# A change to a kernel

A Trainium2 kernel in raw Bass. Each change is traced through the code before it is run; then its result is given, and at the end why.

## The inputs

From the reference program:

~~~python
D_MODEL = 1024
BATCH = 1
SEQ = 256
DEPTH = 1
D_MIX = D_MODEL
ATTN_WIDTH = D_MIX // 2
CONV_WIDTH = D_MIX - ATTN_WIDTH
N_HEADS = 8
HEAD_DIM = ATTN_WIDTH // N_HEADS
CONV_KERNEL = 31
MOBA_BLOCK = 256
MOBA_TOPK = 3
Q_CHUNK = 64
ROPE_THETA = 10000.0
D_FF = -(-8 * D_MODEL // (3 * 256)) * 256
EPS = 1e-6
D_IN = 3 * ATTN_WIDTH + 2 * CONV_WIDTH
DEPTH_2 = 2
CHUNK = 64
Q_BLOCK = 128
N_MIXERS = 2
N_HEADS_2 = 16
HEAD_DIM_2 = 64
D_ATT = N_HEADS_2 * HEAD_DIM_2
SSM_GROUP = 16
D_SSM = D_MODEL
N_GROUPS = D_SSM // SSM_GROUP
STATE = 64
_FF_RAW = -(-8 * D_MODEL // 3)
D_FF_2 = -(-_FF_RAW // 256) * 256
N_FOX = (DEPTH_2 + 1) // 2
N_S5 = DEPTH_2 // 2
DT_MIN = 1e-3
DT_MAX = 1e-1
_drawn_inputs = setup_inputs
def setup_inputs(seed=0):
    out = dict(first_inputs(seed))
    for name, value in second_inputs(seed + 1).items():
        if name != "x":
            out[name + "_2"] = value
    return out
def setup_inputs(seed=0):
    import zlib
    import numpy as np
    out = dict(_drawn_inputs(seed))
    spreads = {}
    factors = {'norm1_g': 3.243,
     'glu_b': 3.31,
     'q_norm_g': 8.0,
     'k_norm_g': 8.0,
     'conv_ln_g': 3.288,
     'conv_ln_b': 3.356,
     'norm2_g': 2.704,
     'fox_q_gain_2': 4.9,
     'fox_k_gain_2': 4.862,
     's5_lam_re_2': 200.0,
     'mix_post_gain_2': 12.055,
     'ffn_pre_gain_2': 7.476,
     'ffn_post_gain_2': 42.208,
     's5_log_dt_2': 54.784,
     's5_lam_im_2': 50.032,
     's5_b_re_2': 64.0,
     's5_b_im_2': 64.0,
     's5_c_re_2': 64.0,
     's5_c_im_2': 64.0}
    for name, (base, spread) in spreads.items():
        noise = np.random.default_rng([zlib.crc32(name.encode()), seed]).standard_normal(out[name].shape)
        drawn = base * np.exp(spread * noise) if base else spread * noise
        out[name] = jnp.asarray(drawn.astype(out[name].dtype))
    for name, factor in factors.items():
        out[name] = (out[name] * factor).astype(out[name].dtype)
    return out
~~~

## The kernel

This version passes the check below. Parts that the changes do not touch are left out, as marked.

~~~python
import math
from contextlib import ExitStack
import numpy as np
import concourse.bass as bass
from concourse import mybir
F32 = mybir.dt.float32
F32R = mybir.dt.float32r
BF16 = mybir.dt.bfloat16
ACT = mybir.ActivationFunctionType
ALU = mybir.AluOpType
AX = mybir.AxisListType
P = 128
TOK = 256
RT = TOK // P
D = 1024
KT = D // P
# ... lines 17 to 19 left out
EPS = 1e-6
HD = 64
H1 = 8
H2 = 16
# ... lines 24 to 30 stand in the diff
NCH = TOK // T
GB = 4
NBLK = NG // GB
UNIT = 2048
# ... lines 35 to 37 left out
class Program:
    def __init__(self, nc, ctx, io):
        self.nc, self.ctx, self.io = nc, ctx, io
        self.sems = {}
# ... lines 42 to 51 stand in the diff
                 "pm1", "f3", "pf1"), 1),
        "rstd": (("n1", "q", "k", "ln", "f1", "fp", "blk0", "blk1", "blk2", "blk3", "pm0", "f2", "pf0", "s",
                  "pm1", "f3", "pf1"), 1),
        "x_ready": (("f1", "fp", "pm0", "pf0", "pm1", "pf1"), 2),
# ... lines 56 to 73 left out
    def sem(self, name):
        shared, _ = self.resolve(name)
        if shared not in self.sems:
            self.sems[shared] = self.ctx.enter_context(self.nc.semaphore(shared))
        return self.sems[shared]
    def past(self, name, value):
        return self.sem(name), self.resolve(name)[1] + value
    def plan_units(self):
        io = self.io
        self.units = []
        self.first = {}
        def rows_by(w, cols, width):
            return w[:, cols:cols + width].rearrange("(k p) c -> p k c", p=P)
        def feature_pairs(name, w, c0, n):
            self.first[name] = len(self.units)
            for i in range(n):
                self.units.append((rows_by(w, c0 + 256 * i, 256), 8))
        def half_k(name, w, c0, blocks):
            self.first[name] = len(self.units)
            for b in range(blocks):
                for hk in range(2):
                    v = w[hk * 512:(hk + 1) * 512, c0 + 512 * b:c0 + 512 * b + 512]
                    self.units.append((v.rearrange("(k p) c -> p k c", p=P), 4))
        def k_pairs(name, w, n):
            self.first[name] = len(self.units)
            for i in range(n):
                self.units.append((w[i * 256:(i + 1) * 256, :].rearrange("(k p) c -> p k c", p=P), 2))
# ... lines 101 to 112 left out
        ffn("f1", io["w_gate"][0], io["w_up"][0], io["w_down"][0])
        fox = io["fox_w_in_2"][0]
        for name, c0 in (("fox", D), ("q0", 0), ("v0", 2 * D), ("k1", D + 512), ("q1", 512), ("v1", 2 * D + 512),
                         ("g0", 3 * D), ("g1", 3 * D + 512)):
# ... lines 117 to 124 stand in the diff
        nc, ctx = self.nc, self.ctx
        end = nc.sbuf_usable_end
        cur = (nc.sbuf_base + 63) // 64 * 64
        def at(name, shape, dt, offset):
            return nc.alloc_sbuf_tensor_at(name, shape, dt, offset=offset)
# ... lines 130 to 135 left out
        self.where = {}
        self.x = fixed("x_res", [P, RT, D], F32)
        self.nat = fixed("nat", [P, RT, D], F32)
        self.actH = fixed("actH", [P, KT, TOK], F32R)
        self.actL = fixed("actL", [P, KT, TOK], F32R)
# ... lines 141 to 143 left out
        self.gb = [fixed(f"postgain{i}", [P, D], F32) for i in range(2)]
# ... lines 145 to 147 left out
        self.swap = fixed("swap", [P, P], F32)
# ... lines 149 to 151 left out
        self.vec, self.taps = self.vectors[:, 0:VCOLS], self.vectors[:, VCOLS:]
# ... lines 153 to 162 left out
        R0 = cur
# ... lines 164 to 204 left out
        self.qn, self.kn = pen("qn", [P, RT, AW]), pen("kn", [P, RT, AW])
# ... lines 206 to 235 left out
        self.RTab = pen("RTab", [P, NG, P])
        self.OTab = pen("OTab", [P, NG, P])
        self.Uall = pen("Uall", [P, 16, 4, NCH])
        self.CT, self.ST = pen("CT", [P, NG, NCH]), pen("ST", [P, NG, NCH])
# ... lines 240 to 261 stand in the diff
    def load_unit(self, sp, n0, view, it=0):
        n = n0 + 4 * it
        if n0 >= RAW:
            sp.wait_ge(self.lo_done, n - RAW + 1)
        k = view.shape[1]
        dst = self.wraw[:, n0 % RAW, :].rearrange("p (k c) -> p k c", k=k)
        sp.dma_start(dst, view).then_inc(self.landed[n0 % RAW], 16)
    def split_high(self, act, n0, it=0):
        n = n0 + 4 * it
        act.wait_ge(self.landed[n0 % RAW], 16 * (n0 // RAW + 1) + 16 * it)
        if n0 >= RING:
            act.wait_ge(self.used, n - RING + 1)
        act.activation(self.whi[:, n0 % RING, :], self.wraw[:, n0 % RAW, :], ACT.Copy).then_inc(self.hi_done, 1)
    def split_low(self, dve, n0, it=0):
        n = n0 + 4 * it
# ... lines 277 to 295 stand in the diff
            pe.wait_ge(self.lo_done, n0 + 1)
        s = n0 % RING
        ka = 4 * half + k
        if ready is not None:
            pe.wait_ge(*self.past(ready, ka + 1))
        wh, wl = self.whi[:, s, k * 512:(k + 1) * 512], self.wlo[:, s, k * 512:(k + 1) * 512]
        for r in range(RT):
            out = self.ps[:, banks[r], :]
            xh, xl = self.actH[:, ka, r * P:(r + 1) * P], self.actL[:, ka, r * P:(r + 1) * P]
            pe.matmul(out, xh, wh, start=(ka == 0), stop=False)
            pe.matmul(out, xh, wl, start=False, stop=False)
            last = pe.matmul(out, xl, wh, start=False, stop=(ka == KT - 1))
        if k == 3:
            last.then_inc(self.used, 1)
# ... lines 310 to 321 stand in the diff
                     for t in (self.whi, self.wlo)]
                st, sp_ = k0 + k == 0, k0 + k == kn - 1
                for c in range(2):
                    pe.matmul(self.ps[:, base + 2 * r + c, :], h, w[0][c], start=st, stop=False)
                for c in range(2):
                    pe.matmul(self.ps[:, base + 2 * r + c, :], h, w[1][c], start=False, stop=False)
                for c in range(2):
                    last = pe.matmul(self.ps[:, base + 2 * r + c, :], l, w[0][c], start=False, stop=sp_)
        last.then_inc(self.used, 1)
# ... lines 331 to 333 left out
    def pe_turn(self, pe, st, banks, n=KT, natural_ready=None):
        tp = self.sem(st + "_transposed")
        for kt in range(n):
            if kt >= len(banks):
                pe.wait_ge(*self.past(st + "_act_ready", kt - len(banks) + 1))
            for r in range(RT):
                if kt == 0:
                    pe.wait_ge(*self.past(st + "_nat_ready", r + 1))
                last = pe.transpose(self.tp_spot(kt, banks)[:, r * P:(r + 1) * P],
                                    self.nat[:, r, kt * P:(kt + 1) * P], self.ident[:])
            last.then_inc(tp, 1)
    def act_turn(self, act, st, banks, n=KT, gain=None):
        for kt in range(n):
            act.wait_ge(*self.past(st + "_transposed", kt + 1))
            g = 1.0 if gain is None else self.vec[:, gain + kt:gain + kt + 1]
            act.activation(self.actH[:, kt, :], self.tp_spot(kt, banks), ACT.Copy, scale=g)\
               .then_inc(self.sem(st + "_high_ready"), 1)
    def dve_turn(self, dve, st, banks, n=KT, gain=None):
        for kt in range(n):
            dve.wait_ge(*self.past(st + "_high_ready", kt + 1))
            hi = self.actH[:, kt, :].bitcast(F32)
            if gain is None:
                i = dve.tensor_tensor(self.actL[:, kt, :], self.tp_spot(kt, banks), hi, ALU.subtract)
            else:
                i = dve.scalar_tensor_tensor(self.actL[:, kt, :], self.tp_spot(kt, banks),
                                             self.vec[:, gain + kt:gain + kt + 1], hi, ALU.mult, ALU.subtract)
            i.then_inc(self.sem(st + "_act_ready"), 1)
    def act_squares(self, act, st, src, ready=None, values=None):
# ... lines 362 to 378 left out
    def acc_row(self, base, r):
        return self.ps[:, base + 2 * r:base + 2 * r + 2, :]
# ... lines 381 to 394 left out
    def pe_pair(self, pe, st, n0, a, f0, it=0, f_step=0, ready=None):
# ... lines 396 to 402 left out
    def act_pair(self, act, st, n0, a, f0, it=0, f_step=0):
# ... lines 404 to 414 left out
    def dve_pair(self, dve, st, n0, a, f0, it=0, f_step=0):
# ... lines 416 to 438 left out
    def pe_ffn(self, pe, st, a, prep=False):
        n = self.first[st + ".up"]
        act_ready = st + "_act_ready"
# ... lines 442 to 445 left out
        base = self.ffn_banks(a)[2]
# ... lines 447 to 470 left out
    def pool_prep(self, pool, b0, it=0, step=0):
# ... lines 472 to 494 left out
    def pe_prep(self, pe, a, b0, it=0, step=0):
# ... lines 496 to 509 left out
    def act_prep(self, act, a, b0, it=0, step=0):
# ... lines 511 to 528 left out
    def pe_attention(self, pe, st, heads, qt, kt, v, p, pt, sb, tb, o_at, between=None):
        h0, h1 = heads
        def scores(h):
# ... lines 532 to 534 left out
            for r in range(RT):
# ... lines 536 to 538 left out
                last = pe.matmul(self.ps[:, b, c0 + nk - P:c0 + nk], self.identb[:], self.maskb[:],
                                 start=False, stop=True)
            last.then_inc(self.sem(st + "_scores"), 1)
        def turn(h):
# ... lines 543 to 545 left out
            for i in range(3):
                last = pe.transpose(self.ps[:, tb[h % 2], i * P:(i + 1) * P], p[:, h % 2, i * P:(i + 1) * P],
                                    self.ident[:])
            last.then_inc(self.sem(st + "_turned"), 1)
        def values(h):
            pe.wait_ge(*self.past(st + "_pt", h + 1))
            for r in range(RT):
                for k in range(r + 1):
                    i = r + k
                    last = pe.matmul(o_at(r, h), pt[:, h % 2, i * P:(i + 1) * P],
# ... lines 556 to 596 left out
    def pe_heads(self, pe, st, src, heads, ready, value, banks, first_fill):
        pe.wait_ge(*self.past(ready, value))
        w = src.shape[-1]
        for f in range((heads[1] - heads[0]) // 2):
# ... lines 601 to 603 left out
            for i in range(2):
                for r in range(RT):
                    c = (2 * i + r) * P
                    last = pe.transpose(self.ps[0:w, banks[n % 2], c:c + P], src[:, r, heads[0] + 2 * f + i, :],
# ... lines 608 to 619 left out
        self.eng, self.sem, self.n = eng, sem, 0
    def step(self, ins):
        ins.then_inc(self.sem, 1)
        self.n += 1
        return self.n
    def wait(self, n=None):
# ... lines 626 to 636 left out
        c.step(pool.affine_select(out=t, in_=t, compare_op=op, fill=fill, base=base,
                                  pattern=[[step, t.shape[-1]]], channel_multiplier=mult))
# ... lines 639 to 658 left out
def powers(c, pool, tr, ti, base, tmp1, tmp2, count):
# ... lines 660 to 665 left out
    while n < count - 1:
        k = min(n, count - 1 - n)
        b = [t[:, :, n:n + 1].to_broadcast([P, NG, k]) for t in (tr, ti)]
# ... lines 669 to 674 stand in the diff
PI_C = float(np.float32(TWO_PI - PI_A - PI_B))
ROUND = 12582912.0
def pool_s5_scalars(m, c, pool):
# ... lines 678 to 695 left out
    tt(s["den"], s["den"], s["m1"], ALU.add).then_inc(m.sem("den"), 1)
# ... lines 697 to 745 left out
def pool_s5_phases(m, c, pool):
# ... lines 747 to 760 left out
    powers(c, pool, m.CT, m.ST, (cr, ci), m.ctmp1, m.ctmp2, NCH)
    c(pool.tensor_scalar(m.ST[64:128, :, :], m.ST[64:128, :, :], -1.0, None, ALU.mult))
    c.step(pool.memset(m.D0[:, :, 0:1], 0.0))
# ... lines 764 to 770 stand in the diff
def build(nc, io, out):
    with ExitStack() as ctx:
        m = Program(nc, ctx, io)
        sem, ps, first = m.sem, m.ps, m.first
# ... lines 775 to 807 left out
        def _(pool):
# ... lines 809 to 813 left out
            for i in range(2):
                for r in range(RT):
                    g = m.qkg[:, i, :]
                    c.step(pool.tensor_tensor(m.ropeg[:, i, r, 0, :], m.rope[:, r, 0, :], g, ALU.mult))
                    for h in range(2):
                        a, b = slice(32 * h, 32 * h + 32), slice(32 - 32 * h, 64 - 32 * h)
                        last = pool.tensor_tensor(m.ropeg[:, i, r, 1, a], m.rope[:, r, 1, a], m.qkg[:, i, b],
# ... lines 821 to 828 left out
            def conv(k0, k1):
                acc = m.cacc[:, 2, :]
                for k in range(k0, k1):
# ... lines 832 to 838 left out
                    else:
                        pool.tensor_tensor(acc, acc, m.ctmp[:], ALU.add).then_inc(sem("conv_pool"), 1)
# ... lines 841 to 873 left out
            for j in range(4):
                pool.wait_ge(*m.past("vs_done", j + 1))
                g = slice(16 * j, 16 * j + 16)
                pool.tensor_tensor(m.V[:, g, :], m.V[:, g, :], m.CT[:, g, :], ALU.mult).then_inc(sem("vc"), 1)
            for j in range(4):
# ... lines 879 to 888 stand in the diff
        @block.tensor
        def _(pe):
            idn = m.ident
# ... lines 892 to 895 left out
            for name, banks in (("q", (4, 5)), ("k", (6, 7)), ("v", (0, 1))):
                if name == "v":
                    pe.wait_ge(*m.past("glu", 4))
# ... lines 899 to 905 left out
            def conv_and_norm(i):
                h, part = divmod(i, 3)
                if h < 4:
                    for k in range(TAPG * h + 3 * part, min(TAPG * h + 3 * part + 3, TAPG * h + TAPG, TAPS)):
                        if k % TAPG == 0:
                            pe.wait_ge(*m.past("dtaps_ready", h + 1))
                        last = pe.matmul(ps[:, 2, 0:TOK], m.dtaps[:, k % (2 * TAPG), :], m.hpad[:, 3, k:k + TOK],
                                         start=(k == 0), stop=(k == TAPS - 1))
                    if part == 2:
                        last.then_inc(sem("conv_tensor"), 1)
                elif (h, part) == (5, 0):
                    pe.wait_ge(*m.past("conv_done", 1))
                    pe.wait_ge(*m.past("conv_pool", 1))
                    for j in range(4):
                        last = pe.matmul(ps[:, 3, 0:TOK], m.ones[:], m.cacc[:, j, :], start=(j == 0), stop=(j == 3))
                    last.then_inc(sem("ln_sum"), 1)
                elif (h, part) == (7, 0):
                    pe.wait_ge(*m.past("ln_sq", 1))
                    for r in range(RT):
                        for j in range(4):
                            last = pe.matmul(ps[:, 3, r:r + 1], m.csq[:, j, r * P:(r + 1) * P], m.ones[:, 0:1],
                                             start=(j == 0), stop=(j == 3))
                    last.then_inc(sem("ln_second"), 1)
# ... lines 929 to 932 left out
            ao = (("ao_act_ready", 1),)
# ... lines 934 to 945 left out
            for r in range(RT):
                for k in range(KT):
                    xh, xl = m.actH[:, k, r * P:(r + 1) * P], m.actL[:, k, r * P:(r + 1) * P]
# ... lines 949 to 951 left out
                    last = pe.matmul(o, xl, m.wfH[:, k, :], start=False, stop=(k == KT - 1))
# ... lines 953 to 995 left out
            for i in range(4):
                m.mm_k_pair(pe, first["o2"] + i, 4, m.actH, m.actL, 2 * i, KT,
                            (("fo_act_ready", 2 * i + 1),))
# ... lines 999 to 1012 stand in the diff
            pe.wait_ge(*m.past("u_out_a", 2))
            pe.wait_ge(*m.past("u_out_d", 2))
# ... lines 1015 to 1021 stand in the diff
                pe.wait_ge(*m.past(ready, value))
                pe.matmul(ps[:, bank, :], m.swap[:],
# ... lines 1024 to 1048 stand in the diff
        def _(act):
            s5 = {k: v[:] for k, v in m.small.items()}
            for t, name in ((m.vectors, "vectors"), (m.lamdt, "lamdt")):
                act.dma_start(t[:], io[name]).then_inc(sem(name + "_in"), 16)
# ... lines 1053 to 1062 left out
            act.dma_start(m.rope[:], io["rope"]).then_inc(sem("qk_in"), 16)
            act.dma_start(m.Bri[:], io["s5_b"]).then_inc(sem("b_in"), 16)
            act.dma_start(m.C12[:], io["s5_c"]).then_inc(sem("c_in"), 16)
# ... lines 1066 to 1070 left out
            for j in range(4):
                act.wait_ge(m.used, first["u"] + 3 + j // 2)
                act.activation(m.csig[:, j, :], ps[:, 2 + j // 2, (j % 2) * TOK:(j % 2 + 1) * TOK], ACT.Sigmoid,
                               bias=m.vec[:, GLUB + 4 + j:GLUB + 5 + j]).then_inc(sem("sig"), 1)
# ... lines 1075 to 1077 left out
            def head_squares(st, banks, unit, sq):
                act.wait_ge(m.used, unit)
                for r in range(RT):
                    act.activation(sq[:, r, :], ps[:, banks[r], :], ACT.Square).then_inc(sem(st + "_sq"), 1)
            act.wait_ge(*m.past("glu", 4))
# ... lines 1083 to 1139 left out
            act.dma_start(m.gb[0][:], io["mix_post_gain_2"][0:1, :].to_broadcast([P, D])).then_inc(sem("gain0_in"), 16)
            act.dma_start(m.gb[1][:], io["ffn_post_gain_2"][0:1, :].to_broadcast([P, D])).then_inc(sem("gain1_in"), 16)
# ... lines 1142 to 1151 left out
            def block_out(i, banks):
                act.wait_ge(m.used, n + 2 * i + 2)
                half = i // 3 if i < 6 else i - 6
                for r in range(RT):
                    b = ps[:, banks[r], :]
                    if i < 6 and i % 3 < 2:
                        t = (m.ka, m.qa)[i % 3]
                        act.activation(t[:, r, 8 * half:8 * half + 8, 0:HD], b.rearrange("p (h d) -> p h d", d=HD),
                                       ACT.Copy).then_inc(sem("fox_out"), 1)
# ... lines 1161 to 1191 left out
            act.wait_ge(m.used, n + 4)
            m.act_squares(act, "pm0", lambda r: m.acc_row(4, r))
            m.act_squares(act, "f2", lambda r: m.x[:, r, :], "pm0_x_ready", (1, 2))
            act.dma_start(m.gb[0][:], io["mix_post_gain_2"][1:2, :].to_broadcast([P, D])).then_inc(sem("gain0_in"), 16)
            m.act_turn(act, "f2", (0, 1, 2, 3), gain=FFNPRE)
            m.split_high(act, n + 5)
            m.act_ffn(act, "f2", 4)
            n = first["s"]
            act.wait_ge(m.used, n)
            m.act_squares(act, "pf0", lambda r: m.acc_row(0, r))
# ... lines 1202 to 1276 stand in the diff
            m.act_squares(act, "f3", lambda r: m.x[:, r, :], "pm1_x_ready", (1, 2))
            m.act_turn(act, "f3", (0, 1, 2, 3), gain=FFNPRE + 8)
            m.split_high(act, n + 5)
            m.act_ffn(act, "f3", 4)
            act.wait_ge(m.used, len(m.units))
            m.act_squares(act, "pf1", lambda r: m.acc_row(0, r))
        @block.vector
        def _(dve):
# ... lines 1285 to 1292 left out
            for j in range(4):
                dve.wait_ge(*m.past("sig", j + 1))
                dve.scalar_tensor_tensor(m.hpad[:, j, TAPS - 1:], ps[:, j // 2, (j % 2) * TOK:(j % 2 + 1) * TOK],
                                         m.vec[:, GLUB + j:GLUB + j + 1], m.csig[:, j, :], ALU.add, ALU.mult)\
                   .then_inc(sem("glu"), 1)
# ... lines 1298 to 1303 left out
            def conv(count):
                for _ in range(min(count, len(taps_left))):
# ... lines 1306 to 1308 left out
                    if k == 0:
                        if j == 0:
                            dve.wait_ge(*m.past("glu", 4))
# ... lines 1312 to 1474 left out
            for r in range(RT):
# ... lines 1476 to 1478 left out
                dve.tensor_tensor(t, t, m.ga[:, r, 512:D], ALU.mult).then_inc(sem("fo_nat_ready"), 1)
# ... lines 1480 to 1486 left out
            m.split_low(dve, n + 5)
            m.dve_ffn(dve, "f2", 4)
            m.dve_postnorm(dve, "pf0", 0, m.gb[1], "gain1_in", 16)
# ... lines 1490 to 1520 stand in the diff
                dve.tensor_tensor_scan(flat(m.W[:, grp[j], :]), flat(m.D0[:, grp[j], :]), flat(m.V[:, grp[j], :]), 0.0,
                                       ALU.mult, ALU.add).then_inc(sem("scanned"), 1)
            dve.wait_ge(*m.past("scanned", 4))
# ... lines 1524 to 1552 stand in the diff
            m.dve_turn(dve, "f3", (0, 1, 2, 3), gain=FFNPRE + 8)
            m.split_low(dve, n + 5)
# ... lines 1555 to 1561 stand in the diff
    inv = np.float32(10000.0) ** (-np.arange(0, HD, 2, dtype=np.float32) / np.float32(HD))
    ang = pos[:, None] * inv[None, :]
    cos, sin = np.cos(ang), np.sin(ang)
    table = np.stack([np.concatenate([cos, cos], 1), np.concatenate([-sin, sin], 1)], 1).astype(np.float32)
    return table.reshape(RT, P, 2, HD).transpose(1, 0, 2, 3)
def lay_out(inputs):
    a = {name: np.asarray(inputs[name]) for name in inputs}
# ... lines 1569 to 1576 stand in the diff
    arrays["lamdt"] = np.stack([twice(a["s5_lam_re_2"][0].T), twice(a["s5_lam_im_2"][0].T),
                                np.broadcast_to(a["s5_log_dt_2"], (P, NG))], 1)
    arrays["head_gains"] = np.concatenate([a[n].reshape(1, HD) for n in ("q_norm_g", "k_norm_g", "fox_q_gain_2",
# ... lines 1580 to 1584 left out
def kernel(**inputs):
# ... lines 1586 to 1589 left out
    io = {name: nc.dram_tensor(f"in_{name}", a.shape, mybir.dt.from_np(a.dtype), kind="ExternalInput").ap()
# ... lines 1591 to 1595 left out
~~~

## The check

Each version is built for the chip and then run in the instruction-level simulator with its race detector on. The run must end, and the outputs must be finite and agree with the reference within bounds. A version can fail by a data race, a semaphore race, a deadlock, NaN or inf, wrong values, a read of memory that it has not written, or a refusal by the build. The simulator fills memory that was never written with NaN and refuses most reads of bytes that still belong to an earlier tile.

## Change 1, to the kernel above

~~~diff
--- before.py
+++ after.py
@@ -24,7 +24,7 @@
 AW = H1 * HD
 TAPS = 31
 TAPG = 8
-VCOLS = 72
+VCOLS = 80
 NG = 64
 SC = 16
 T = 8
@@ -42,10 +42,10 @@
         self.plan_units()
         self.place()
     KINDS = {
-        "nat_ready": (("n1", "ao", "f1", "fp", "fo", "f2", "s", "yg", "yo", "f3"), 2),
-        "transposed": (("n1", "ao", "f1", "fp", "fo", "f2", "s", "yg", "yo", "f3"), 8),
-        "high_ready": (("n1", "ao", "f1", "fp", "fo", "f2", "s", "yg", "yo", "f3"), 8),
-        "act_ready": (("n1", "ao", "f1", "fp", "fo", "f2", "s", "yg", "yo", "f3"), 8),
+        "nat_ready": (("n1", "ao", "f1", "fp", "fo", "f2", "s", "f3"), 2),
+        "transposed": (("n1", "ao", "f1", "fp", "fo", "f2", "s", "f3"), 8),
+        "high_ready": (("n1", "ao", "f1", "fp", "fo", "f2", "s", "yg", "f3"), 8),
+        "act_ready": (("n1", "ao", "f1", "fp", "fo", "f2", "s", "yg", "f3"), 8),
         "squares": (("n1", "f1", "fp", "pm0", "f2", "pf0", "s", "pm1", "f3", "pf1"), 2),
         "head_sums": (("q", "k", "ln", "blk0", "blk1", "blk2", "blk3"), 1),
         "var": (("n1", "q", "k", "ln", "f1", "fp", "blk0", "blk1", "blk2", "blk3", "pm0", "f2", "pf0", "s",
@@ -117,8 +117,8 @@
             half_k(name, fox, c0, 1)
         k_pairs("o2", io["fox_w_out_2"][0], 4)
         ffn("f2", io["ffn_w_gate_2"][0], io["ffn_w_up_2"][0], io["ffn_w_down_2"][0])
-        half_k("s", io["s5_w_in_2"][0], 0, 2)
-        k_pairs("glu", io["s5_w_glu_2"][0], 4)
+        feature_pairs("s", io["s5_w_in_2"][0], 0, 4)
+        feature_pairs("glu", io["s5_w_glu_2"][0], 0, 4)
         k_pairs("o3", io["s5_w_out_2"][0], 4)
         ffn("f3", io["ffn_w_gate_2"][1], io["ffn_w_up_2"][1], io["ffn_w_down_2"][1])
     def place(self):
@@ -240,22 +240,21 @@
         d0 = pen.cur
         self.D0 = pen("D0", [P, NG, NCH])
         self.X33 = at("X33", [P, NG, NCH + 1], F32, d0)
-        self.dsk = self.gb[1]
+        self.uT = self.nat[:].rearrange("p h (t j c) -> p h t j c", t=T, j=4)
         self.TTab = at("TTab", [P, NG, P], F32, R0)
-        self.sgl = at("sgl", [P, RT, D], F32, R0)
+        self.sgT, self.yoT = (at(n, [P, KT, TOK], F32, R0 + 8192 * i) for i, n in enumerate(("sgT", "yoT")))
+        self.yoH, self.yoL = (at(n, [P, KT, TOK], F32R, R0 + 8192 * i) for i, n in ((2, "yoH"), (3, "yoL")))
+        self.ygT = at("ygT", [P, KT, TOK], F32, self.where["Uall"])
         self.V = at("Vst", [P, NG, NCH], F32, self.where["actH"])
         self.W = at("Wst", [P, NG, NCH], F32, self.where["actL"])
-        self.Un = at("Un", [P, T, 16, SC], F32, self.where["actH"])
         self.Ur = at("Ur", [P, 16, T, SC], F32, self.where["actL"])
-        self.Ysb = at("Ysb", [P, T, 16, SC], F32, self.where["actH"])
-        self.ud = at("ud", [P, RT, D], F32, self.where["actL"])
+        self.Ysb = at("Ysb", [P, T, 16, SC], F32, self.where["CT"])
         self.ctmp1 = at("ctmp1", [P, NG, 16], F32, self.where["Uall"])
         self.ctmp2 = at("ctmp2", [P, NG, 16], F32, self.where["Uall"] + 4096)
         self.ps = ctx.enter_context(nc.psum_tensor("ps", [P, 8, 512], F32))
         dr = lambda n, s: nc.dram_tensor(n, s, F32, kind="Internal").ap()
         self.Rd, self.Od = dr("R_dram", [P, NG, P]), dr("O_dram", [P, NG, P])
         self.Kd = dr("K_dram", [SC, NG, 2 * P])
-        self.ud_d, self.yd_d = dr("u_dram", [TOK, D]), dr("y_dram", [TOK, D])
         s = self.sem
         self.landed = [s(f"raw_landed{i}") for i in range(RAW)]
         self.hi_done, self.lo_done, self.used = s("hi_done"), s("lo_done"), s("unit_used")
@@ -277,19 +276,19 @@
         dve.wait_ge(self.hi_done, n + 1)
         dve.tensor_tensor(self.wlo[:, n0 % RING, :], self.wraw[:, n0 % RAW, :],
                           self.whi[:, n0 % RING, :].bitcast(F32), ALU.subtract).then_inc(self.lo_done, 1)
-    def mm_features(self, pe, n0, bank, it=0, ready=None):
+    def mm_features(self, pe, n0, bank, it=0, ready=None, order=range(KT)):
         pe.wait_ge(self.lo_done, n0 + 4 * it + 1)
         s = n0 % RING
         for f in range(2):
             out = self.ps[:, bank, f * TOK:(f + 1) * TOK]
-            for k in range(KT):
+            for i, k in enumerate(order):
                 if ready is not None and f == 0:
-                    pe.wait_ge(*self.past(ready, k + 1))
+                    pe.wait_ge(*self.past(ready, i + 1))
                 c = k * 256 + f * P
                 wh, wl = self.whi[:, s, c:c + P], self.wlo[:, s, c:c + P]
-                pe.matmul(out, wh, self.actH[:, k, :], start=(k == 0), stop=False)
+                pe.matmul(out, wh, self.actH[:, k, :], start=(i == 0), stop=False)
                 pe.matmul(out, wh, self.actL[:, k, :], start=False, stop=False)
-                last = pe.matmul(out, wl, self.actH[:, k, :], start=False, stop=(k == KT - 1))
+                last = pe.matmul(out, wl, self.actH[:, k, :], start=False, stop=(i == KT - 1))
         last.then_inc(self.used, 1)
     def mm_quarter(self, pe, n0, banks, half, k, ready=None):
         if k == 0:
@@ -310,12 +309,12 @@
     def mm_half_k(self, pe, n0, banks, half, ready=None):
         for k in range(4):
             self.mm_quarter(pe, n0, banks, half, k, ready)
-    def mm_k_pair(self, pe, n0, base, xh, xl, k0, kn, waits=()):
+    def mm_k_pair(self, pe, n0, base, xh, xl, k0, kn, waits=(), step=1):
         pe.wait_ge(self.lo_done, n0 + 1)
         s = n0 % RING
         for k in range(2):
             for name, value in waits:
-                pe.wait_ge(*self.past(name, value + k))
+                pe.wait_ge(*self.past(name, value + step * k))
             for r in range(RT):
                 h, l = xh[:, k0 + k, r * P:(r + 1) * P], xl[:, k0 + k, r * P:(r + 1) * P]
                 w = [[t[:, s, k * 1024 + c * 512:k * 1024 + (c + 1) * 512] for c in range(2)]
@@ -669,6 +668,7 @@
         cmul(c, pool, (tr[:, :, n + 1:n + 1 + k], ti[:, :, n + 1:n + 1 + k]),
              (tr[:, :, 1:1 + k], ti[:, :, 1:1 + k]), b, (tmp1[:, :, 0:k], tmp2[:, :, 0:k]), None)
         n += k
+Y_ORDER = (0, 2, 4, 6, 1, 3, 5, 7)
 TWO_PI = 2 * math.pi
 PI_A = 6.28125
 PI_B = math.floor((TWO_PI - PI_A) * 2 ** 21) / 2 ** 21
@@ -764,7 +764,7 @@
     c.step(pool.tensor_copy(m.D0[:, :, 1:NCH], mg.unsqueeze(2).to_broadcast([P, NG, NCH - 1])))
     c.wait()
     pool.memset(m.zero1[:], 0.0).then_inc(m.sem("phases"), 1)
-N1, N2, MIXPRE, FFNPRE, GLUB, DWB, LNG, LNB = 0, 8, 16, 32, 48, 56, 60, 64
+N1, N2, MIXPRE, FFNPRE, GLUB, DWB, LNG, LNB, SKIP = 0, 8, 16, 32, 48, 56, 60, 64, 68
 def units_done(h):
     done = lambda h: 6 + 3 * h // 4 if h <= 8 else 12 + (h - 8) // 2
     return range(done(h), done(h + 1))
@@ -879,10 +879,6 @@
                 pool.wait_ge(*m.past("zs_done", j + 1))
                 g = slice(16 * j, 16 * j + 16)
                 pool.tensor_tensor(m.W[:, g, :], m.W[:, g, :], m.CT[:, g, :], ALU.mult).then_inc(sem("zc"), 1)
-            pool.wait_ge(*m.past("u_back", 32))
-            pool.wait_ge(*m.past("d_in", 16))
-            for r in range(RT):
-                pool.tensor_tensor(m.ud[:, r, :], m.ud[:, r, :], m.dsk[:], ALU.mult).then_inc(sem("du"), 1)
             m.pool_rstd(pool, "pm1", 2, D, "pm1_squares", 2)
             m.pool_rstd(pool, "f3", 2, D, "f3_squares", 2)
             m.pool_rstd(pool, "pf1", 2, D, "pf1_squares", 2)
@@ -999,14 +995,22 @@
             m.pe_turn(pe, "f2", (0, 1, 2, 3))
             m.pe_ffn(pe, "f2", 4)
             m.pe_turn(pe, "s", (4, 5, 6, 7))
-            for b in range(2):
-                for h in range(2):
-                    m.mm_half_k(pe, first["s"] + 2 * b + h, (2 * b, 2 * b + 1), h,
-                                "s_act_ready" if b == 0 else None)
-            pe.wait_ge(*m.past("ur_a", 1))
-            pe.wait_ge(*m.past("ur_d", 1))
+            for i in range(4):
+                m.mm_features(pe, first["s"] + i, i, ready="s_act_ready" if i == 0 else None)
+            pe.wait_ge(*m.past("ut_a", 2))
+            pe.wait_ge(*m.past("ut_d", 2))
+            for h in range(2):
+                for t in range(T):
+                    i = T * h + t
+                    last = pe.transpose(ps[:, 4 + i // 4, (i % 4) * P:(i % 4 + 1) * P],
+                                        m.uT[:, h, t, :, :].rearrange("p j c -> p (j c)"), idn[:])
+                    if i % 4 == 3:
+                        last.then_inc(sem("u_chunked"), 1)
             for q in range(16):
-                last = pe.transpose(ps[:, 4 + q // 4, (q % 4) * P:(q % 4 + 1) * P],
+                if q % 8 == 0:
+                    pe.wait_ge(*m.past("ur_a", q // 8 + 1))
+                    pe.wait_ge(*m.past("ur_d", q // 8 + 1))
+                last = pe.transpose(ps[:, q // 4, (q % 4) * P:(q % 4 + 1) * P],
                                     m.Ur[:, q, :, :].rearrange("p t c -> p (t c)"), idn[:])
                 if q % 4 == 3:
                     last.then_inc(sem("u_turned"), 1)
@@ -1015,7 +1019,7 @@
             pe.wait_ge(*m.past("r_in", 16))
             for j in range(4):
                 for q in range(16):
-                    last = pe.matmul(ps[:, j, q * NCH:(q + 1) * NCH], m.RTab[:, 16 * j + q, :], m.Uall[:, q, j, :],
+                    last = pe.matmul(ps[:, 4 + j, q * NCH:(q + 1) * NCH], m.RTab[:, 16 * j + q, :], m.Uall[:, q, j, :],
                                      start=True, stop=True)
                 last.then_inc(sem("v_done"), 1)
             def swap(j, src, bank, ready, value, done):
@@ -1024,25 +1028,32 @@
                           src[:, 16 * j:16 * j + 16, :].rearrange("p g c -> p (g c)"), start=True, stop=True)\
                   .then_inc(sem(done), 1)
             for j in range(4):
-                swap(j, m.V, 4 + j, "vo_a" if j < 2 else "vo_d", j % 2 + 1, "vs_done")
+                swap(j, m.V, j, "vo_a" if j < 2 else "vo_d", j % 2 + 1, "vs_done")
             for j in range(4):
-                swap(j, m.W, j, "scanned", j + 1, "zs_done")
+                swap(j, m.W, 4 + j, "scanned", j + 1, "zs_done")
             pe.wait_ge(*m.past("t_in", 16 * T))
             pe.wait_ge(*m.past("o_in", 16))
             pe.wait_ge(*m.past("states", 4))
             for q in range(16):
                 for j in range(4):
-                    o = ps[32 * j:32 * j + 32, 4 + q // 4, (q % 4) * P:(q % 4 + 1) * P]
+                    o = ps[32 * j:32 * j + 32, q // 4, (q % 4) * P:(q % 4 + 1) * P]
                     pe.matmul(o, m.Uall[:, q, j, :], m.TTab[:, 16 * j + q, :], start=True, stop=False)
                     last = pe.matmul(o, m.X33[:, 16 * j + q, 0:NCH], m.OTab[:, 16 * j + q, :], start=False, stop=True)
                 if q % 4 == 3:
                     last.then_inc(sem("y_done"), 1)
-            m.pe_turn(pe, "yg", (0, 1, 2, 3))
+            for h in range(2):
+                pe.wait_ge(*m.past("y_out_a", h + 1))
+                pe.wait_ge(*m.past("y_out_d", h + 1))
+                for t in range(T):
+                    i = T * h + t
+                    last = pe.transpose(ps[:, 4 + i // 4, (i % 4) * P:(i % 4 + 1) * P],
+                                        m.Ysb[:, t, 8 * h:8 * h + 8, :].rearrange("p q c -> p (q c)"), idn[:])
+                last.then_inc(sem("y_turned"), 1)
             for i in range(4):
-                m.mm_k_pair(pe, first["glu"] + i, 4, m.actH, m.actL, 2 * i, KT, (("yg_act_ready", 2 * i + 1),))
-            m.pe_turn(pe, "yo", (0, 1, 2, 3))
+                m.mm_features(pe, first["glu"] + i, i, ready="yg_act_ready" if i == 0 else None,
+                              order=Y_ORDER)
             for i in range(4):
-                m.mm_k_pair(pe, first["o3"] + i, 4, m.actH, m.actL, 2 * i, KT, (("yo_act_ready", 2 * i + 1),))
+                m.mm_k_pair(pe, first["o3"] + i, 4, m.yoH, m.yoL, 2 * i, KT, (("yo_low", i + 1),), step=0)
             m.pe_turn(pe, "f3", (0, 1, 2, 3))
             m.pe_ffn(pe, "f3", 4)
         @block.scalar
@@ -1202,75 +1213,63 @@
             act.dma_start(m.RTab[:], m.Rd).then_inc(sem("r_in"), 16)
             act.dma_start(m.OTab[:], m.Od).then_inc(sem("o_in"), 16)
             m.act_squares(act, "s", lambda r: m.x[:, r, :], "pf0_x_ready", (1, 2))
-            act.dma_start(m.dsk[:], io["s5_d_2"].to_broadcast([P, D])).then_inc(sem("d_in"), 16)
+            act.wait_ge(*m.past("pf0_normed", 2))
+            act.dma_start(m.gb[1][:], io["ffn_post_gain_2"][1:2, :].to_broadcast([P, D])).then_inc(sem("gain1_in"), 16)
             m.act_turn(act, "s", (4, 5, 6, 7), gain=MIXPRE + 8)
+            def yo_high(i):
+                act.wait_ge(*m.past("gated", i + 1))
+                act.activation(m.yoH[:, 2 * i:2 * i + 2, :], m.yoT[:, 2 * i:2 * i + 2, :], ACT.Copy)\
+                   .then_inc(sem("yo_high"), 1)
             m.split_high(act, n + 1)
-            m.split_high(act, n + 2)
-            m.split_high(act, n + 3)
-            act.wait_ge(m.used, n + 2)
-            act.activation(m.nat[:, 0, 0:512], ps[:, 0, :], ACT.Copy).then_inc(sem("u_nat_a"), 1)
-            m.split_high(act, n + 4)
-            act.wait_ge(m.used, n + 4)
-            act.activation(m.nat[:, 0, 512:D], ps[:, 2, :], ACT.Copy).then_inc(sem("u_nat_a"), 1)
-            act.wait_ge(*m.past("u_nat_a", 2))
-            act.dma_start(m.ud_d[0:P, :], m.nat[:, 0, :]).then_inc(sem("u_stored"), 16)
-            act.wait_ge(*m.past("u_nat_d", 2))
-            act.dma_start(m.ud_d[P:2 * P, :], m.nat[:, 1, :]).then_inc(sem("u_stored"), 16)
-            m.split_high(act, n + 5)
-            act.wait_ge(*m.past("u_stored", 32))
-            def chunked(dram, j):
-                return dram.rearrange("(c t) f -> c t f", t=T)[:, :, 256 * j:256 * j + 256]
-            for j in range(4):
-                act.dma_start(m.Un[32 * j:32 * j + 32].rearrange("p t q c -> p t (q c)"), chunked(m.ud_d, j))\
-                   .then_inc(sem("un_in"), 16)
-            act.wait_ge(*m.past("un_in", 64))
-            act.activation(m.Ur[:, 0:8, :, :], m.Un[:, :, 0:8, :].rearrange("p t q c -> p q t c"), ACT.Copy)\
-               .then_inc(sem("ur_a"), 1)
+            for i in range(4):
+                m.split_high(act, n + 2 + i)
+                if i % 2 == 0:
+                    act.wait_ge(m.used, n + i + 1)
+                    act.activation(m.uT[:, :, :, i, :], ps[:, i, :].rearrange("p (h c t) -> p h t c", h=2, t=T),
+                                   ACT.Copy).then_inc(sem("ut_a"), 1)
+            for h in range(2):
+                act.wait_ge(*m.past("u_chunked", 2 * h + 1))
+                act.activation(m.Ur[:, 8 * h:8 * h + 8, 0:4, :].rearrange("p q t c -> p t q c"),
+                               ps[:, 4 + 2 * h, :].rearrange("p (t q c) -> p t q c", t=4, q=8), ACT.Copy)\
+                   .then_inc(sem("ur_a"), 1)
             for b in range(2):
                 act.wait_ge(*m.past("u_turned", b + 1))
                 act.activation(m.Uall[:, 4 * b:4 * b + 4, :, :],
-                               ps[:, 4 + b, :].rearrange("p (q j c) -> p q j c", q=4, j=4), ACT.Copy)\
+                               ps[:, b, :].rearrange("p (q j c) -> p q j c", q=4, j=4), ACT.Copy)\
                    .then_inc(sem("u_out_a"), 1)
             for j in range(2):
                 act.wait_ge(*m.past("v_done", j + 1))
-                act.activation(m.V[:, 16 * j:16 * j + 16, :], ps[:, j, :].rearrange("p (g c) -> p g c", c=NCH), ACT.Copy)\
+                act.activation(m.V[:, 16 * j:16 * j + 16, :], ps[:, 4 + j, :].rearrange("p (g c) -> p g c", c=NCH),
+                               ACT.Copy)\
                    .then_inc(sem("vo_a"), 1)
             act.wait_ge(*m.past("v_done", 4))
             for s in range(T):
                 act.dma_start(m.TTab[SC * s:SC * s + SC, :, :], m.Kd[:, :, P - SC * s:2 * P - SC * s])\
                    .then_inc(sem("t_in"), 16)
-            act.wait_ge(*m.past("states", 4))
-            for r in range(RT):
-                act.dma_start(m.ud[:, r, :], m.ud_d[r * P:(r + 1) * P, :]).then_inc(sem("u_back"), 16)
-            for b in range(2):
+            for b in (0, 2):
                 act.wait_ge(*m.past("y_done", b + 1))
                 act.activation(m.Ysb[:, :, 4 * b:4 * b + 4, :].rearrange("p t q c -> p q t c"),
-                               ps[:, 4 + b, :].rearrange("p (q t c) -> p q t c", q=4, t=T), ACT.Copy)\
+                               ps[:, b, :].rearrange("p (q t c) -> p q t c", q=4, t=T), ACT.Copy)\
                    .then_inc(sem("y_out_a"), 1)
-            act.wait_ge(*m.past("y_out_a", 2))
-            act.wait_ge(*m.past("y_out_d", 2))
-            for j in range(4):
-                act.dma_start(chunked(m.yd_d, j), m.Ysb[32 * j:32 * j + 32].rearrange("p t q c -> p t (q c)"))\
-                   .then_inc(sem("y_stored"), 16)
-            act.wait_ge(*m.past("y_stored", 64))
-            for r in range(RT):
-                act.dma_start(m.nat[:, r, :], m.yd_d[r * P:(r + 1) * P, :]).then_inc(sem(f"y_in{r}"), 16)
-            act.wait_ge(*m.past("du", 2))
-            act.dma_start(m.gb[1][:], io["ffn_post_gain_2"][1:2, :].to_broadcast([P, D])).then_inc(sem("gain1_in"), 16)
-            for r in range(RT):
-                act.wait_ge(*m.past("y_sum", r + 1))
-                act.activation(m.nat[:, r, :], m.nat[:, r, :], ACT.Gelu_apprx_tanh).then_inc(sem("yg_nat_ready"), 1)
-            m.act_turn(act, "yg", (0, 1, 2, 3))
+            for i, kt in enumerate(Y_ORDER + (None,)):
+                if kt is not None:
+                    act.wait_ge(*m.past("y_sum", i + 1))
+                    act.activation(m.ygT[:, kt, :], m.ygT[:, kt, :], ACT.Gelu_apprx_tanh).then_inc(sem("gelu"), 1)
+                if i > 0:
+                    act.wait_ge(*m.past("gelu", i))
+                    act.activation(m.actH[:, Y_ORDER[i - 1], :], m.ygT[:, Y_ORDER[i - 1], :], ACT.Copy)\
+                       .then_inc(sem("yg_high_ready"), 1)
             n = first["glu"]
-            for i in range(3):
+            for i in range(4):
                 m.split_high(act, n + 2 + i)
-            act.wait_ge(m.used, n + 4)
-            for r in range(RT):
-                act.activation(m.sgl[:, r, :].rearrange("p (a b) -> p a b", a=2), m.acc_row(4, r), ACT.Sigmoid)\
+                act.wait_ge(m.used, n + i + 1)
+                act.activation(m.sgT[:, 2 * i:2 * i + 2, :], ps[:, i, :].rearrange("p (k t) -> p k t", k=2), ACT.Sigmoid)\
                    .then_inc(sem("glu_sig"), 1)
-            m.act_turn(act, "yo", (0, 1, 2, 3))
+                if i > 0:
+                    yo_high(i - 1)
+            yo_high(3)
             n = first["o3"]
-            for i in range(4):
+            for i in range(1, 4):
                 m.split_high(act, n + 1 + i)
             act.wait_ge(m.used, n + 4)
             m.act_squares(act, "pm1", lambda r: m.acc_row(4, r))
@@ -1490,31 +1489,32 @@
             n = first["s"]
             m.dve_scale(dve, "s")
             m.dve_turn(dve, "s", (4, 5, 6, 7), gain=MIXPRE + 8)
-            for i in range(1, 4):
-                m.split_low(dve, n + i)
-            dve.wait_ge(m.used, n + 2)
-            dve.tensor_copy(m.nat[:, 1, 0:512], ps[:, 1, :]).then_inc(sem("u_nat_d"), 1)
-            m.split_low(dve, n + 4)
-            dve.wait_ge(m.used, n + 4)
-            dve.tensor_copy(m.nat[:, 1, 512:D], ps[:, 3, :]).then_inc(sem("u_nat_d"), 1)
-            m.split_low(dve, n + 5)
-            dve.wait_ge(*m.past("un_in", 64))
-            dve.tensor_copy(m.Ur[:, 8:16, :, :], m.Un[:, :, 8:16, :].rearrange("p t q c -> p q t c"))\
-               .then_inc(sem("ur_d"), 1)
+            m.split_low(dve, n + 1)
+            for i in range(4):
+                m.split_low(dve, n + 2 + i)
+                if i % 2 == 1:
+                    dve.wait_ge(m.used, n + i + 1)
+                    dve.tensor_copy(m.uT[:, :, :, i, :], ps[:, i, :].rearrange("p (h c t) -> p h t c", h=2, t=T))\
+                       .then_inc(sem("ut_d"), 1)
+            for h in range(2):
+                dve.wait_ge(*m.past("u_chunked", 2 * h + 2))
+                dve.tensor_copy(m.Ur[:, 8 * h:8 * h + 8, 4:8, :].rearrange("p q t c -> p t q c"),
+                                ps[:, 5 + 2 * h, :].rearrange("p (t q c) -> p t q c", t=4, q=8))\
+                   .then_inc(sem("ur_d"), 1)
             for b in range(2, 4):
                 dve.wait_ge(*m.past("u_turned", b + 1))
                 dve.tensor_copy(m.Uall[:, 4 * b:4 * b + 4, :, :],
-                                ps[:, 4 + b, :].rearrange("p (q j c) -> p q j c", q=4, j=4)).then_inc(sem("u_out_d"), 1)
+                                ps[:, b, :].rearrange("p (q j c) -> p q j c", q=4, j=4)).then_inc(sem("u_out_d"), 1)
             flat = lambda a: a.rearrange("p g c -> p (g c)")
             grp = [slice(16 * j, 16 * j + 16) for j in range(4)]
             for j in range(2, 4):
                 dve.wait_ge(*m.past("v_done", j + 1))
-                dve.tensor_copy(m.V[:, grp[j], :], ps[:, j, :].rearrange("p (g c) -> p g c", c=NCH))\
+                dve.tensor_copy(m.V[:, grp[j], :], ps[:, 4 + j, :].rearrange("p (g c) -> p g c", c=NCH))\
                    .then_inc(sem("vo_d"), 1)
             dve.wait_ge(*m.past("phases", 1))
             for j in range(4):
                 dve.wait_ge(*m.past("vs_done", j + 1))
-                k = c.step(dve.tensor_tensor(flat(m.W[:, grp[j], :]), ps[:, 4 + j, :], flat(m.ST[:, grp[j], :]), ALU.mult))
+                k = c.step(dve.tensor_tensor(flat(m.W[:, grp[j], :]), ps[:, j, :], flat(m.ST[:, grp[j], :]), ALU.mult))
                 dve.wait_ge(*m.past("vc", j + 1))
                 c.wait(k)
                 c(dve.tensor_tensor(m.V[:, grp[j], :], m.V[:, grp[j], :], m.W[:, grp[j], :], ALU.add))
@@ -1524,29 +1524,46 @@
             c.step(dve.memset(m.X33[:, :, 0:1], 0.0))
             for j in range(4):
                 dve.wait_ge(*m.past("zs_done", j + 1))
-                c(dve.tensor_tensor(flat(m.V[:, grp[j], :]), ps[:, j, :], flat(m.ST[:, grp[j], :]), ALU.mult))
+                c(dve.tensor_tensor(flat(m.V[:, grp[j], :]), ps[:, 4 + j, :], flat(m.ST[:, grp[j], :]), ALU.mult))
                 dve.wait_ge(*m.past("zc", j + 1))
                 dve.tensor_tensor(m.X33[:, grp[j], 1:NCH + 1], m.W[:, grp[j], :], m.V[:, grp[j], :], ALU.subtract)\
                    .then_inc(sem("states"), 1)
-            for b in range(2, 4):
+            for b in (1, 3):
                 dve.wait_ge(*m.past("y_done", b + 1))
                 dve.tensor_copy(m.Ysb[:, :, 4 * b:4 * b + 4, :].rearrange("p t q c -> p q t c"),
-                                ps[:, 4 + b, :].rearrange("p (q t c) -> p q t c", q=4, t=T)).then_inc(sem("y_out_d"), 1)
-            for r in range(RT):
-                dve.wait_ge(*m.past(f"y_in{r}", 16))
-                dve.wait_ge(*m.past("du", r + 1))
-                dve.tensor_tensor(m.nat[:, r, :], m.nat[:, r, :], m.ud[:, r, :], ALU.add).then_inc(sem("y_sum"), 1)
-            m.dve_turn(dve, "yg", (0, 1, 2, 3))
+                                ps[:, b, :].rearrange("p (q t c) -> p q t c", q=4, t=T)).then_inc(sem("y_out_d"), 1)
+            def yg_low(i):
+                kt = Y_ORDER[i]
+                dve.wait_ge(*m.past("yg_high_ready", i + 1))
+                dve.tensor_tensor(m.actL[:, kt, :], m.ygT[:, kt, :], m.actH[:, kt, :].bitcast(F32), ALU.subtract)\
+                   .then_inc(sem("yg_act_ready"), 1)
+            for i, kt in enumerate(Y_ORDER):
+                j, h = divmod(kt, 2)
+                dve.wait_ge(*m.past("y_turned", h + 1))
+                yT = ps[:, 4 + 2 * h:6 + 2 * h, :].rearrange("p b (t j c) -> p (b t) j c", t=4, j=4)
+                dve.scalar_tensor_tensor(m.ygT[:, kt, :].rearrange("p (c t) -> p t c", t=T), m.uT[:, h, :, j, :],
+                                         m.vec[:, SKIP + kt:SKIP + kt + 1], yT[:, :, j, :], ALU.mult, ALU.add)\
+                   .then_inc(sem("y_sum"), 1)
+                if i > 2:
+                    yg_low(i - 3)
+            for i in range(5, 8):
+                yg_low(i)
+            def yo_low(i):
+                dve.wait_ge(*m.past("yo_high", i + 1))
+                t = slice(2 * i, 2 * i + 2)
+                dve.tensor_tensor(m.yoL[:, t, :], m.yoT[:, t, :], m.yoH[:, t, :].bitcast(F32), ALU.subtract)\
+                   .then_inc(sem("yo_low"), 1)
             n = first["glu"]
-            for i in range(3):
+            for i in range(4):
                 m.split_low(dve, n + 2 + i)
-            for r in range(RT):
-                dve.wait_ge(*m.past("glu_sig", r + 1))
-                dve.tensor_tensor(m.nat[:, r, :], m.nat[:, r, :], m.sgl[:, r, :], ALU.mult)\
-                   .then_inc(sem("yo_nat_ready"), 1)
-            m.dve_turn(dve, "yo", (0, 1, 2, 3))
+                dve.wait_ge(*m.past("glu_sig", i + 1))
+                t = slice(2 * i, 2 * i + 2)
+                dve.tensor_tensor(m.yoT[:, t, :], m.ygT[:, t, :], m.sgT[:, t, :], ALU.mult).then_inc(sem("gated"), 1)
+                if i > 0:
+                    yo_low(i - 1)
+            yo_low(3)
             n = first["o3"]
-            for i in range(4):
+            for i in range(1, 4):
                 m.split_low(dve, n + 1 + i)
             m.dve_postnorm(dve, "pm1", 4, m.gb[0], "gain0_in", 32)
             m.dve_scale(dve, "f3")
@@ -1555,7 +1572,7 @@
             m.dve_ffn(dve, "f3", 4)
             m.dve_postnorm(dve, "pf1", 0, m.gb[1], "gain1_in", 32)
 BIG = ["x", "w_in", "w_out", "w_gate", "w_up", "w_down", "fox_w_in_2", "fox_b_f_2", "fox_w_out_2", "s5_w_in_2",
-       "s5_d_2", "s5_w_glu_2", "s5_w_out_2", "mix_post_gain_2", "ffn_post_gain_2", "ffn_w_gate_2", "ffn_w_up_2",
+       "s5_w_glu_2", "s5_w_out_2", "mix_post_gain_2", "ffn_post_gain_2", "ffn_w_gate_2", "ffn_w_up_2",
        "ffn_w_down_2"]
 def rope_table():
     pos = np.arange(TOK, dtype=np.float32)
@@ -1569,8 +1586,8 @@
     pieces = lambda v: v.reshape(-1, P).T
     twice = lambda v: np.concatenate([v, v], 0)
     vec = [pieces(a[n]) for n in ("norm1_g", "norm2_g", "mix_pre_gain_2", "ffn_pre_gain_2", "glu_b", "dw_b",
-                                  "conv_ln_g", "conv_ln_b")]
-    vec.append(np.zeros((P, VCOLS - 68), np.float32))
+                                  "conv_ln_g", "conv_ln_b", "s5_d_2")]
+    vec.append(np.zeros((P, VCOLS - SKIP - KT), np.float32))
     taps = a["dw_w"][0].reshape(TAPS, 4, P).transpose(2, 0, 1).reshape(P, TAPS * 4)
     arrays = {name: a[name] for name in BIG}
     arrays["vectors"] = np.concatenate(vec + [taps], 1)
~~~

### Trace

1. The hunks in order.
 - VCOLS 72→80, so `taps` starts at column 80.
 - KINDS drops "yg"/"yo" from nat_ready and transposed, and "yo" from high_ready/act_ready.
 - Units "s" and "glu" become feature_pairs, 4 each.
 - Placement: uT views nat; sgT, yoT, yoH, yoL sit at R0 + 0/8192/16384/24576; ygT at Uall; Ysb at CT. Un, ud, dsk, sgl and the DRAM bounces go.
 - mm_features gains `order`; mm_k_pair gains `step`.
 - SKIP=68.
 - Pool loses the `du` product.
 - PE, ACT and DVE S5 code is rewritten, with PSUM halves 0-3 and 4-7 exchanged.
 - Host: s5_d_2 moves into vectors.

2. Unit counts. half_k "s" with 2 blocks gave 4 units; feature_pairs gives 4. k_pairs glu gave 4, now 4. Unit width is 8*256=2048=UNIT. Later indices do not move.

3. Vector columns. norm1 8, norm2 8, mixpre 16, ffnpre 16, glu_b 8, dw_b 4, ln 4+4 = 68; s5_d adds 8 = 76; the zeros are 80-68-8=4. Total 80. `pieces` gives column kt = features 128kt..; SKIP+kt matches, if s5_d_2 holds 1024 values, which the old `[P, D]` broadcast implies.

4. Split schedule around "s". Is each unit split once? Old ACT: n+1..n+5 (n+5 = glu+1). New: n+1, then n+2..n+5. Same set. Glu loop: n+2..n+5 with n=glu, so glu+2, glu+3, o3+0, o3+1. Old: glu+2..glu+4 (o3+0), then o3 range(4) gives o3+1..o3+4. New: range(1,4) gives o3+2..o3+4. Complete; DVE has the same sets.

5. Ring progress. RING is unseen, but `split_high` waits `used >= n-RING+1`. Old order split n+2 and n+3 before waiting used n+2, with the last unit needed n+1. New order at i=0: split n+2 needs used n+3-RING; with RING=2 that is used n+1, unit n done, which only needs n split. Then wait used n+1. i=1: split n+3 needs used n+2; unit n+1 was split. i=2: split n+4 needs used n+3, unit n+2. No cycle with RING 2. If RING were larger, easier. lo_done: DVE's i=1 wait of used n+2 needs units n, n+1, split. In order.
 Raw loading: `load_unit` waits lo_done only, unaffected.

6. Feature matmul of "s". Bank i holds f=0,1 as 256 tokens each: feature tile 2i+f. ready: `past("s_act_ready", i+1)`, 8 increments from dve_turn. Banks 0-3 against s_turn banks 4-7: disjoint. Were banks 0-3 last read by pf0? ACT squares and postnorm of pf0 read bank 0-3; s_turn depends on x from pf0, so ordered, for postnorm reading before x_ready. DVE order then s_scale; fine.

7. uT. `nat[:].rearrange("p h (t j c) -> ...", t=8, j=4)`: c = 1024/32=32. PSUM `(h c t)` with h=2, t=8: 512/16=32 = c. For bank i, h = feature half f, so feature tile 2i+h; j=i. Token = 8c+t. uT[:, h, t, i, c]. Output `[p, h, t, c]` from `uT[:, :, :, i, :]` matches `p h t c`. A 4-D pattern: partition plus h,t,c. Legal. ACT i=0,2 waits used n+1, n+3; DVE i=1,3 waits n+2, n+4. Each increments twice; PE waits 2 and 2. Is nat free? It held s_scale output read by pe_turn "s"; used n+1 on PE follows those transposes. Engine pairs on one bank: ACT reads bank 0 after both f groups. Good.

8. Chunk transposes. i=8h+t, bank 4+i//4 = 4..7. Input uT[:,h,t] is [128, (j c)=128], transposed to partitions (j c), columns feature-in-tile p. Are banks 4-7 read by s turn? used n+1 via s_act_ready 8 follows DVE's last read of the low part; ACT high precedes it. Good. u_chunked: incremented at i=3,7,11,15, values 1..4. ACT h: waits 1, 3, reads bank 4, 6; DVE waits 2, 4, reads 5, 7. Columns `(t q c)`, t=4,q=8: c=16=SC. Feature = 128*(2j+h)+16q+c = group 16j + 8h+q. Ur[:, 8h+q, t, c] on partition (j,chunk). ACT t 0:4, DVE 4:8. Matches the old Un layout (partition 32j+c, features 256j). Ur lives in actL: readers of actL are the "s" matmuls, complete at used n+4, implied by ut_a 2 and ut_d 2 and transposes. Good.

9. Ur transposes to bank q//4. Banks 0-3: read by uT copies, whose completion PE waited (ut 2, 2). For q%8==0 waits ur_a, ur_d 1 then 2. Bank 0..3. Uall copies: ACT b 0,1, DVE 2,3. Does Uall still overlap ctmp1/ctmp2 of pool phases? Both before and after; Uall written on u_turned with no phases wait in either. Pool's `powers` for CT uses ctmp at Uall; phases run where? The printed lines do not place the call; the ordering is unchanged in kind, though Uall writes come earlier now that no DRAM round trip delays them. An earlier arrival is not an ordering change unless timing had hidden it; the race detector judges ordering. Which wait orders Uall after `powers`? Old path: u_out followed u_turned with no pool term visible, except pool_rstd for "s", which precedes s_nat_ready. If pool runs phases before the "s" rstd, it is ordered in both. This edge is identical before and after.

10. RTab matmuls into banks 4-7: prior readers ur_a/ur_d, waited 2. v copied to V (actH). actH readers "s" matmuls done. swap into bank j: `pe.matmul(ps[:, j])` after Uall copies read banks 0-3; PE waits u_out_a 2, u_out_d 2. zs into 4+j: V copies of 4+j waited? swap V waits vo_a 1,2 and vo_d 1,2 all before on PE. Good. y into bank q//4: bank j read by DVE at W product; scanned waited (4). W reads: done. Good; also states 4.

11. TTab at R0, via ACT DMA after v_done 4: same as before.

12. Ysb at CT. Pool reads CT for vc and zc; y_done needs states 4, which needs zc 4. Good. Ysb is 8*16*16*4=8192 bytes; CT is 64*32*4=8192. Does it reach ST? No. Does anything on R0+0..32768 collide? TTab is 64*128*4=32768, exactly R0..R0+32768. sgT,yoT,yoH,yoL cover the same, all after the y matmuls. RTab etc. not overlapped beyond TTab's extent.

13. Y transposes. Ysb[32j+c, t, q, cc]. ACT b=0,2 (y_done 1,3), DVE b=1,3 (2,4). PE h waits y_out_a h+1, y_out_d h+1: h=0 needs b=0,1, q 0..7. Input Ysb[:, t, 8h:8h+8, :] → 128 contiguous. Output bank 4+i//4 of h: 4,5 then 6,7; partitions feature, columns (j c). Banks 4-7 zs reads by DVE: states 4 waited. y_turned increments at each h end. DVE: yT banks 4+2h..6+2h, "(t j c)" t=4,j=4, c=32; `p b (t j c) -> p (b t) j c`: b stride 512, t stride 128, so 4*128=512, mergeable. yT[:, :, j, :] is p t c.

14. DVE of bank 4,5 while PE writes 6,7 for h=1: kt order (0,2,4,6) uses h=0 first, waits y_turned 1. Different banks. Good. ygT at Uall: Uall is 16*4*32*4=8192 bytes, ygT 8*256*4=8192. Uall read by y matmuls, finished by y_done 4; y_turned 1 needs only y_out for b=0,1 → y_done 2!

15. Check that: PE order is strict, all 16 q of y matmuls are issued before the h=0 transposes; MATMULs complete in program order per the Trainium skill's TensorE page. y_turned fires at completion of a later PE instruction, so all y matmuls have read Uall. Closed. uT in nat is intact: old nat writers gone.

16. ygT out `(c t) -> p t c`: token 8c+t. in0 uT[:, h, :, j, :] is [p,t,c]: 3-D. One PSUM input. scalar_tensor_tensor: u*D + y. Good. j,h=divmod(kt,2): tile 2j+h. Good.

17. Gelu in place on ygT; then the high copy to actH after gelu i. ACT writes actH[kt] (8 KB V region). V readers: PE swaps, done; Pool's vc product, DVE's add and scan, and X33 subtraction, before states. Ordered. actL = W: zc, X33 reads before states; done by DVE. Is ACT after W? actL written by DVE, whose own X33 reads of W/V signalled states; y_sum chain through PE waits states 4. Good. yg_low deadlock: DVE i=3 calls yg_low(0), waits yg_high_ready 1, from ACT after i=1 (y_sum 2). Fine. i=7: yg_low(4) needs high 5, ACT at i=5 needs y_sum 6. Fine.

18. Glu matmul in banks 0-3: prior readers Ysb copies. PE waited y_out_a 2, y_out_d 2. ready order: yg_act_ready i+1 pairs with Y_ORDER[i]. Start at i==0. Good. Semaphore base: `past` for the kinds adds the sum of the earlier stages' counts; yg after s: 8 increments each, f3 next; high_ready 8 increments, correct. nat_ready/transposed skip yg/yo, and pe_turn f3 uses consistent positions.

19. Sigmoid: bank i `(k t)`, k=2 → sgT[2i+k]. sgT in TTab bytes; y matmuls done. gated: DVE yoT = ygT*sgT. yo_high(i-1) waits gated. ACT i: wait used, sigmoid, yo_high(i-1). DVE i: split_low, glu_sig i+1, gated, yo_low(i-1) waits yo_high i. ACT loop i=1: split_high n+3 needs used..., glu_sig 2, then yo_high(0) needs gated 1. DVE at i=1 gives gated 2 then yo_low(0) waits yo_high 1. ACT splits: i=2: split_high n+4 needs used (RING2) n+3 (unit glu+2), which was split at i=0 with low at DVE i=0. OK. i=3: split_high o3+1 needs used through glu+3, low at DVE i=1. OK. Under RING 2 all fine.

20. o3: mm_k_pair waits yo_low i+1, step=0, both k; yoH/yoL tiles 2i,2i+1. Accumulates banks 4-7: read earlier by DVE y_sum; the yg_act_ready chain covers that. ACT range(1,4): n+2..n+4; n+2 needs used of o3+0. Fine.
 f3 turn banks 0-3: readers sigmoid; yo_low chain. nat written by ACT's pm1 squares, later by dve_scale f3: uT readers on DVE are covered by ACT's y_sum waits. Earlier PE transposes done.

21. gain1 DMA: now after `pf0_normed` 2, an unseen semaphore inside dve_postnorm; the code for its increment is left out. dve_postnorm pf0 reads gb[1]; if the name is incremented twice by that helper the wait closes. The old code loaded dsk into gb[1] right after the squares with pf0_x_ready waits, implying that x_ready already followed; the new wait names st + "_normed", plausible for `c`-free helpers. gain1_in 32 for pf1 holds. Could the ACT wait come ahead of something DVE needs? DVE postnorm precedes its "s" work, needing ACT squares and the first `gain1_in` load, both issued earlier, and Pool's rstd.

22. mm_features for other users is unchanged by default order. `Ysb` write by ACT as 4-D out "p q t c": same rearrange as before, read from PSUM bank b. SBUF tile self-consistent. The SKIP scalar vector is loaded with vectors_in early.
 actH as F32R written by Copy: rounding as in act_turn. yoH F32R likewise, 2*256 elements.

23. Weighing. No printed line yields a fault. The riskiest access is the ygT overwrite of Uall after only y_turned 1, closed by TensorE's in-order completion; next is the `pf0_normed` wait, whose increment is left out. The forecast is that the version passes.

Verdict before the run: it passes the check (chance of passing: 80 in 100).

### Result

The version passed the check.

## Why change 1 passed

A near version failed with a data race:

~~~text
RaceCondition: Single-core race (core 0)
READ(wraw_53) without proper synchronization with prior op WRITE(wraw_53) that updates raw_landed1 to 464, but this READ only waited on raw_landed1 >= 448. The prior op is SDMA packets on HWDGE queue of SP (qSPDynamicHW) engines 0,1,2,3,4,5,6,7,8,9,10,11,12,13,14,15 (#115 on engine 0).
Prior Instruction I-393 :  SP DMACopy wait:S[lo_done]>=110 out=[dt.float32@wraw_53_set+2048:[[8192, 128], [256, 8], [1, 256]]] in=[dt.float32@in_ffn_w_up_2_set+2883584:[[2816, 128], [360448, 8], [1, 256]]] queue=qSPDynamicHW mode=Copy oob_is_err=True cce_op=AluOpType.bypass single_packet=False ant_dge_precooked=True  update:S[raw_landed1]+=16
[cut]
~~~

From that version to this one:

~~~diff
--- before.py
+++ after.py
@@ -1272,7 +1272,4 @@
             for i in range(1, 4):
                 m.split_high(act, n + 1 + i)
-            n = first["o3"]
-            for i in range(4):
-                m.split_high(act, n + 1 + i)
             act.wait_ge(m.used, n + 4)
             m.act_squares(act, "pm1", lambda r: m.acc_row(4, r))
~~~

The easiest place to break is the weight stream. The glu loop now runs `for i in range(4):` with `split_high(act, n + 2 + i)`, so its last trip already splits o3+1. The o3 loop must therefore start one later, and `for i in range(1, 4):` gives o3+2 to o3+4. Each unit is split once on ACT, and the same on DVE.

The near version kept a second `range(4)` loop after it, splitting o3+1 to o3+4 again. Its message fits. The load into slot 1 waits `lo_done` >= 110 and brings `raw_landed1` to 464 = 16·29. By `n - RAW + 1` and `16 * (n0 // RAW + 1)`, RAW is 4 and the loaded unit is 113, from `ffn_w_up_2`. The read waited for 448 = 16·28, which is unit 109. Unit 109 is o3+1 if exactly one gate unit of f3 precedes its first up unit; that ordering is left out, so the index is likely, but the three removed lines are the only difference between the versions.

The rule comes from the code: `load_unit` refills a slot once `lo_done` counts the single expected `split_low`. A later `split_high` of the old unit waits only for the old landing count and an old `used` count, and neither orders it with the refill.

On a chip. No chip run of this version is shown, and a pass in the simulator leaves that open.

The trace in hindsight. The forecast was right. Step 4 decided it: it listed glu+2, glu+3, o3+0, o3+1, then o3+2 to o3+4, which is each unit once, and the near version's race is what a second listing causes. Step 5 rested on an assumed RING of 2. Step 9 left open whether `Uall` is ordered after `powers`, and step 21 guessed at the left-out increment of `pf0_normed`; the pass settles both for the checker. Step 15's in-order argument rests on the TensorE page and held.

To carry over. When a prefetch loop is lengthened or a neighbouring loop shortened, list every unit index each engine splits and check that each appears exactly once, since the refill wait counts one split per unit.
